# A change to a kernel

A Trainium2 kernel in Tile for eight cores. Each change is traced through the code before it is run; then its result is given, and at the end why.

## The inputs

From the reference program:

~~~python
D_MODEL = 1024
BATCH = 1
SEQ = 1024
DEPTH = 1
D_MIX = D_MODEL
W_A = D_MIX // 2
HA_HEAD_DIM = 128
HA_HEADS = W_A // HA_HEAD_DIM
W_B = D_MIX - W_A
HB_HEAD_DIM = 64
HB_HEADS = W_B // HB_HEAD_DIM
HGRN_CHUNK = 64
DECAY_LORA = max(32, int(round(1.8 * W_B ** 0.5 / 32)) * 32)
AAA_LORA = max(32, int(round(1.8 * W_B ** 0.5 / 32)) * 32)
GATE_LORA = max(32, int(round(0.6 * W_B ** 0.8 / 32)) * 32)
N_HGRN_COLS = 4 * W_A
N_RWKV_COLS = 3 * W_B + DECAY_LORA + AAA_LORA + GATE_LORA
D_IN_PROJ = N_HGRN_COLS + N_RWKV_COLS
D_FF = ((8 * D_MODEL // 3 + 255) // 256) * 256
NORM_EPS = 1e-6
RWKV_GN_EPS = 64e-5
L2_EPS = 1e-12
kernel_name = 'hybrid_hgrn2_rwkv7_macaron'
_first_inputs = setup_float32
~~~

The reference program's inputs, by name, type and shape, before any split over the cores:

~~~text
x: bfloat16 [1, 1024, 1024]
ffn1_norm: bfloat16 [1, 1024]
ffn1_w_gate: bfloat16 [1, 1024, 2816]
ffn1_w_up: bfloat16 [1, 1024, 2816]
ffn1_w_down: bfloat16 [1, 2816, 1024]
mix_norm: bfloat16 [1, 1024]
w_in: bfloat16 [1, 1024, 3744]
hgrn_lb_logits: bfloat16 [2, 512]
hgrn_out_norm: bfloat16 [1, 512]
rwkv_shift_mu: bfloat16 [1, 1696]
rwkv_w0: bfloat16 [1, 512]
rwkv_w2: bfloat16 [1, 32, 512]
rwkv_a0: bfloat16 [1, 512]
rwkv_a2: bfloat16 [1, 32, 512]
rwkv_g2: bfloat16 [1, 96, 512]
rwkv_k_k: bfloat16 [1, 512]
rwkv_k_a: bfloat16 [1, 512]
rwkv_r_k: bfloat16 [1, 8, 64]
rwkv_gn_w: bfloat16 [1, 512]
rwkv_gn_b: bfloat16 [1, 512]
w_out: bfloat16 [1, 1024, 1024]
ffn2_norm: bfloat16 [1, 1024]
ffn2_w_gate: bfloat16 [1, 1024, 2816]
ffn2_w_up: bfloat16 [1, 1024, 2816]
ffn2_w_down: bfloat16 [1, 2816, 1024]
final_norm: bfloat16 [1024]
~~~

## The kernel

This version passes the check below. Parts that the changes do not touch are left out, as marked.

~~~python
from contextlib import ExitStack
import ml_dtypes
import numpy as np
import concourse.bass as bass
import concourse.tile as tile
from concourse import mybir
_N_CORES = 8
C3 = ("core_a", "core_b", "hbm")
BF = mybir.dt.bfloat16
F32 = mybir.dt.float32
AF = mybir.ActivationFunctionType
OP = mybir.AluOpType
G8 = [list(range(8))]
EM05 = 0.6065306597126334
def input_shard_spec() -> dict[str, tuple]:
    return {
        "x": (None, C3, None),
        "ffn1_w_gate": (None, None, C3),
        "ffn1_w_up": (None, None, C3),
        "ffn1_w_down": (None, C3, None),
        "hgrn_lb_logits": (None, ("core_a", "core_b")),
        "rwkv_w0": (None, C3),
# ... lines 23 to 45 left out
def kernel(tc: tile.TileContext, ins: dict, outs: list) -> None:
    nc = tc.nc
    V, S, P, T = nc.vector, nc.scalar, nc.gpsimd, nc.tensor
    out = outs[0]
    def bc(ap, axis, n):
        a = ap.unsqueeze(axis)
        sh = list(a.shape)
        sh[axis] = n
        return a.to_broadcast(sh)
# ... lines 55 to 60 left out
    ):
        def bank():
            return pp.tile([128, 512], F32, name="b", tag="b", bufs=4)
        def hbank():
            return pp.tile([128, 512], F32, name="h", tag="h", bufs=2)
        def anybank(i):
            return hbank() if i % 3 == 2 else bank()
        tab_np = _tables()
        NT = tab_np.shape[1]
        tab = W.tile([128, NT], BF, name="tab")
# ... lines 71 to 74 left out
        mlT = [tab[:, 256 + 64 * k: 320 + 64 * k] for k in range(6)]
        msc = tab[:, 640:896]
        prow = W.tile([12, 128], BF, name="prow")
        nrow = W.tile([28, 128], BF, name="nrow")
        V.memset(prow[:], 0.0)
        w2f = W.tile([128, 128], BF, name="w2f")
        a2f = W.tile([128, 128], BF, name="a2f")
        P.memset(w2f[:], 0.0)
        P.memset(a2f[:], 0.0)
        def nrow_dma(eng, i, nm):
            eng.dma_start(out=nrow[8 * i:min(8 * i + 8, 28), :], in_=ins[nm].rearrange("o (k p) -> (o k) p", p=128))
        nrow_dma(nc.scalar, 0, "ffn1_norm")
        gcol = W.tile([128, 28], F32, name="gcol")
        nh = W.tile([128, 8], F32, name="nh")
        V.memset(nh[:], -0.5)
        x1 = W.tile([128, 1024], F32, name="x1")
        hall = W.tile([128, 8, 1032], BF, name="hall", tag="hall")
        P.memset(hall[:, :, 0:8], 0.0)
        hown = W.tile([128, 8, 136], BF, name="hown")
        wi_q = W.tile([128, 8, 128], BF, name="wi_q", tag="wi_q")
        wi_f = W.tile([128, 8, 128], BF, name="wi_f", tag="wi_f")
        wvi = W.tile([128, 8, 128], BF, name="wvi")
        wvm = W.tile([128, 8, 64], BF, name="wvm")
        muv = W.tile([128, 64], BF, name="muv")
        omv = W.tile([128, 64], F32, name="omv")
        wi_r = W.tile([128, 8, 64], BF, name="wi_r")
        wi_k = W.tile([128, 8, 64], BF, name="wi_k")
        wi_lo = W.tile([128, 8, 64], BF, name="wi_lo")
        wi_gl = W.tile([128, 8, 96], BF, name="wi_gl")
        g2 = W.tile([96, 512], BF, name="g2")
        wg2 = W.tile([128, 8, 2816], BF, name="wg2")
        wu2 = W.tile([128, 3, 2816], BF, name="wu2")
        oall = W.tile([128, 8, 128], BF, name="oall")
        orc = W.tile([128, 8, 128], BF, name="orc")
        ga = W.tile([128, 512], BF, name="ga")
        gb = W.tile([128, 512], BF, name="gb")
        small = W.tile([128, 64], F32, name="small")
        prm = W.tile([128, 24], F32, name="prm")
        rkb = W.tile([128, 1], BF, name="rkb")
        gnw = W.tile([128, 64], BF, name="gnw")
        gnb = W.tile([128, 64], BF, name="gnb")
        def rstd_of(dst, ss, n, scale, eps, scr):
            V.tensor_scalar(out=scr, in0=ss, scalar1=scale, scalar2=eps, op0=OP.mult, op1=OP.add)
            P.tensor_tensor(out=dst, in0=scr, in1=nh[:, 0:n], op=OP.pow)
        epc = W.tile([128, 4], F32, name="epc")
        for i, v in enumerate((1e-6, 64e-5, 1e-30, -0.6931471805599453)):
            V.memset(epc[:, i:i + 1], v)
        EPS = {1e-6: 0, 64e-5: 1}
        def rstd_act(dst, ss, scale, scr, eps=1e-6, after=None):
            with ExitStack() as es:
                if after is not None:
                    es.enter_context(tc.issue_after(after.ins))
                S.activation(out=scr, in_=ss, func=AF.Ln, scale=scale, bias=epc[:, EPS[eps]:EPS[eps] + 1])
                S.activation(out=dst, in_=scr, func=AF.Exp, scale=-0.5)
# ... lines 129 to 132 left out
        def wsl(c0, n, pid=None, step=0):
            a = ins["w_in"].rearrange("o (k p) n -> p (o k) n", p=128)
            if pid is None:
                return a[:, :, c0:c0 + n]
            return a[:, :, bass.ds(c0 + pid * step, n)]
        with tc.sbuf_pool(name="P1", bufs=1) as A:
            wg1 = A.tile([128, 8, 352], BF, name="wg1")
            wu1 = A.tile([128, 8, 352], BF, name="wu1")
            wd1 = A.tile([128, 3, 1024], BF, name="wd1")
            xo = A.tile([128, 1024], BF, name="xo")
# ... lines 143 to 147 left out
            wi_ga = A.tile([128, 8, 512], BF, name="wi_ga")
            wdr = ins["ffn1_w_down"]
            def load(dst, src):
                corner = dst[0:1, 0, 0:1] if len(dst.shape) == 3 else dst[0:1, 0:1]
                V.memset(corner, 0.0)
                nc.sync.dma_start(out=dst, in_=src)
            def prefetch(step):
                if step == 0:
                    load(wd1[:, 0:2, :], wdr[0, 0:256, :].rearrange("(k p) n -> p k n", p=128))
                    load(wd1[0:96, 2, :], wdr[0, 256:352, :])
                    load(wi_ga[:], wsl(1536, 512))
                elif step == 1:
                    load(wi_k[:], wsl(2560, 64, pid_s, 64))
                    load(wi_r[:], wsl(2048, 64, pid_s, 64))
                    load(wvi[:, :, 0:64], wsl(3072, 64, pid_s, 64))
                    load(wi_lo[:], wsl(3584, 64))
                    load(wi_f[:], wsl(512, 128, pid_s // 2, 128))
                    load(wi_q[:], wsl(0, 128, pid_s // 2, 128))
                    load(wvi[:, :, 64:128], wsl(1024, 64, pid_s, 64))
                    load(wi_gl[:], wsl(3648, 96))
                    load(g2[:], ins["rwkv_g2"][0])
                elif step < 4:
                    q = step - 2
                    load(wg2[:, 2 * q:2 * q + 2, :], wg2r[:, 2 * q:2 * q + 2, :])
                elif step == 6:
                    for q in (2, 3):
                        load(wg2[:, 2 * q:2 * q + 2, :], wg2r[:, 2 * q:2 * q + 2, :])
                    load(wu2[:, 0:2, :], wu2r[:, 0:2, :])
                    load(wu2[:, 2, :], wu2r[:, 2, :])
            aT = A.tile([128, 3, 1024], BF, name="aT")
            dg = A.tile([128, 128], BF, name="dg")
            def gather(src, gcol0):
                with tc.collective(replica_groups=G8, shared_outs=[hall[:]], sems=2) as cc:
                    for hh in range(2):
                        ps = bank()
                        for k4 in range(4):
                            kd = 4 * hh + k4
                            T.matmul(ps[:, k4 * 128:(k4 + 1) * 128], src[:, kd * 128:(kd + 1) * 128], dg[:], start=True, stop=True)
                        ks = slice(4 * hh, 4 * hh + 4)
                        V.tensor_tensor(out=hown[:, ks, 8:136], in0=ps[:].rearrange("p (k t) -> p k t", k=4), in1=bc(gcol[:, gcol0 + 4 * hh:gcol0 + 4 + 4 * hh], 2, 128), op=OP.mult)
                        inc = cc.remote_dma_broadcast_einops(hall[:, ks, 8:1032], hown[:, ks, 8:136], remote_sem=cc.sems[hh], repeat="R P K F -> S P K (R F)")
                        cc.wait_inc(cc.sems[hh], inc, acquire=[hall[:, ks, :]])
            S.preload_act_table_set("natural_log_exp_and_others")
            jk = A.tile([128, 1024], BF, name="jk", tag="jk", bufs=2)
# ... lines 192 to 218 left out
            def gu(ps, w, m, h, kds):
                mm = 128 if m < 2 else 96
                for kd in kds:
                    T.matmul(ps[0:mm, :], w[:, kd, m * 128:m * 128 + mm], hall[:, kd, 8 + h * 512:520 + h * 512], start=(kd == 0), stop=(kd == 7))
            def glu(pg, pu, m, h):
                mm = 128 if m < 2 else 96
                sg = A.tile([128, 512], BF, name="sg", tag="sg", bufs=2)
                si = S.activation(out=sg[0:mm, :], in_=pg[0:mm, :], func=AF.Silu)
                gi = V.tensor_tensor(out=aT[0:mm, m, h * 512:(h + 1) * 512], in0=sg[0:mm, :], in1=pu[0:mm, :], op=OP.mult)
                with tc.issue_after(gi.ins):
                    prefetch(3 * h + m)
# ... lines 230 to 241 left out
            part = A.tile([128, 8, 1024], BF, name="part")
            recv = A.tile([128, 8, 1024], BF, name="recv")
# ... lines 244 to 262 left out
            P.tensor_tensor(out=wvm[:], in0=wvi[:, :, 0:64], in1=bc(muv[:], 1, 8), op=OP.mult)
            P.tensor_tensor(out=wvi[:, :, 0:64], in0=wvi[:, :, 0:64], in1=bc(omv[:], 1, 8), op=OP.mult)
            PIECES = ((0, 512), (512, 256), (768, 256))
            ci = 0
            with tc.collective(replica_groups=G8, shared_outs=[recv[:]], sems=3) as cc:
                for pi, (c0, n) in enumerate(PIECES):
                    per = 512 // n
                    for t2 in range(8 // per):
                        ps = anybank(t2)
                        for u in range(per):
                            tt = per * t2 + u
                            for m in range(3):
                                mm = 128 if m < 2 else 96
                                T.matmul(ps[:, u * n:(u + 1) * n], aT[0:mm, m, tt * 128:(tt + 1) * 128], wd1[0:mm, m, c0:c0 + n], start=(m == 0), stop=(m == 2))
                        dst = part[:, per * t2:per * t2 + per, c0:c0 + n]
                        src = ps[:].rearrange("p (u n) -> p u n", u=per)
                        if t2 % 2 == 0:
                            S.copy(dst, src)
                        else:
                            V.tensor_copy(dst, src)
                    inc = cc.remote_dma_broadcast_einops(recv[:, :, c0:c0 + n], part[:, :, c0:c0 + n], remote_sem=cc.sems[pi], rearrange="R P S F -> S P R F")
                    cc.wait_inc(cc.sems[pi], inc, acquire=[recv[:, :, c0:c0 + n]])
            x1b = A.tile([128, 1024], BF, name="x1b")
            for pi, (c0, n) in enumerate(PIECES):
                cs = slice(c0, c0 + n)
                ps = bank()
                for r in range(8):
                    T.matmul(ps[:, 0:n], ident, recv[:, r, cs], start=(r == 0), stop=(r == 7))
                V.scalar_tensor_tensor(out=x1[:, cs], in0=ps[:, 0:n], scalar=0.5, in1=xo[:, cs], op0=OP.mult, op1=OP.add)
                jk = A.tile([128, 1024], BF, name="jk", tag="jk", bufs=2)
# ... lines 293 to 298 left out
            ps = bank()
            for kd in range(8):
                T.matmul(ps[:], hown[:, kd, 8:136], wi_ga[:, kd, :], start=(kd == 0), stop=(kd == 7))
            tga = A.tile([128, 512], F32, name="tga")
            S.activation(out=tga[:], in_=ps[:], func=AF.Tanh, scale=0.5)
            V.scalar_tensor_tensor(out=tga[:], in0=tga[:], scalar=1.0, in1=ps[:], op0=OP.add, op1=OP.mult)
            V.tensor_scalar(out=ga[:], in0=tga[:], scalar1=0.5, scalar2=None, op0=OP.mult)
        with tc.sbuf_pool(name="M", bufs=1, reuse_waits="tile") as M:
            etag = {"lox": "e0", "rn": "e0", "lw": "e1", "cP": "e2", "DI": "e2", "eX": "eX2", "oa": "ysb", "osq": "yt"}
            flat = lambda t: t[:].rearrange("p j t -> p (j t)")
            def e32(nm, shape=(8, 64)):
                return M.tile([128] + list(shape), F32, name=nm, tag=etag.get(nm, nm))
            def b1(nm):
                return M.tile([128, 8, 64], BF, name=nm, tag=nm)
            def b2(nm, tag=None, bufs=1):
                return M.tile([128, 8, 128], BF, name=nm, tag=tag or nm, bufs=bufs)
            def behind(*insts):
                st = ExitStack()
                for i in insts:
                    st.enter_context(tc.issue_after(i.ins))
                return st
            def psl(p):
                return slice(64 * p, 64 * p + 64)
            rmask = M.tile([128, 16, 64], BF, name="rmask", tag="rmask")
            P.memset(rmask[:], 1.0)
            P.memset(rmask[:, :, 0:1], 0.0)
            id64 = M.tile([128, 64], F32, name="id64")
            id64b = M.tile([128, 64], BF, name="id64b")
# ... lines 327 to 329 left out
            SC = M.tile([128, 8, 4, 64], BF, name="SC", tag="SC")
            GS = [slice(0, 4), slice(4, 8)]
            lastps = [None]
            def proj_shift(wt, halves=range(2), after=None):
                res = []
                for half in halves:
                    ps = bank()
                    o = ps[:, 0:260].rearrange("q (j t) -> q j t", j=4)
                    res.append(o)
                    for halo in range(2):
                        for kd in range(8):
                            for p in range(2):
                                if not halo:
                                    mov = hall[:, kd, 8 + 512 * half:520 + 512 * half].rearrange("q (j t) -> q j t", j=4)[:, :, psl(p)]
                                    dst = o[psl(p), :, 1:65]
                                else:
                                    st = 7 + 512 * half + 64 * p
                                    mov = hall[:, kd, st:st + 3 * 128 + 1:128].unsqueeze(2)
                                    dst = o[psl(p), :, 0:1]
                                with behind(*([after] if after is not None else [])):
                                    lastps[0] = T.matmul(dst, wt[:, kd, :], mov, start=(kd == 0), stop=(kd == 7), skip_group_check=True)
                return res
            def mix(pss, c, dst):
                om = 15 if c == 8 else 12 + c
                tmp = M.tile([128, 8, 64], F32, name="mixt", tag="mixt", bufs=2)
                for half in range(2):
                    o = pss[half]
                    hs = slice(4 * half, 4 * half + 4)
                    S.activation(out=tmp[:, hs, :], in_=o[:, :, 1:65], func=AF.Copy, scale=prm[:, om:om + 1])
                    V.scalar_tensor_tensor(out=dst[:, hs, :], in0=o[:, :, 0:64], scalar=prm[:, c:c + 1], in1=tmp[:, hs, :], op0=OP.mult, op1=OP.add)
            kx, rx = e32("kx"), e32("rx")
            lob, lot = b1("lob"), b1("lot")
            lox = e32("lox")
            mix(proj_shift(wi_lo), 8, lox)
            S.activation(out=lot[:], in_=lox[:], func=AF.Tanh)
            li = V.tensor_copy(lob[:], lox[:])
            with tc.issue_after(li.ins):
                prefetch(6)
            mix(proj_shift(wi_k), 1, kx)
            pz, pa = bank(), bank()
            T.matmul(pz[:], w2f[:], flat(lot), start=True, stop=True)
            pam = T.matmul(pa[:], a2f[:], flat(lob), start=True, stop=True)
            lw, asig = e32("lw"), e32("asig")
            S.activation(out=flat(lw), in_=pz[:], func=AF.Tanh, scale=0.5, bias=prm[:, 16:17])
            S.activation(out=flat(asig), in_=pa[:], func=AF.Tanh, scale=0.5, bias=prm[:, 17:18])
            kkr = e32("kkr")
            V.tensor_scalar(out=flat(kkr), in0=flat(kx), scalar1=prm[:, 5:6], scalar2=None, op0=OP.mult)
            sq = M.tile([128, 512], BF, name="sq", tag="sq")
            S.activation(out=sq[:], in_=flat(kx), func=AF.Square, scale=prm[:, 5:6])
            pre = tc.keep_in_program_order(S.preload_act_table_set("natural_log_exp_and_others"))
            V.tensor_scalar(out=flat(lw), in0=flat(lw), scalar1=1.0, scalar2=-0.5 * EM05, op0=OP.add, op1=OP.mult)
            cP = e32("cP")
            V.tensor_tensor_scan(out=flat(cP), data0=rmask[:, 0:8].rearrange("p j t -> p (j t)"), data1=flat(lw), initial=0.0, op0=OP.mult, op1=OP.add)
            eP, eN, eX, eC = e32("eP"), e32("eN"), e32("eX"), e32("eC")
            V.tensor_tensor(out=flat(eX), in0=flat(cP), in1=flat(lw), op=OP.subtract)
            pr_r = proj_shift(wi_r, (0,), pam)
            pss = bank()
            with behind(lastps[0]):
                ssm = T.matmul(pss[:], onesbd, sq[:], start=True, stop=True)
            pr_r += proj_shift(wi_r, (1,), ssm)
            ar = lastps[0]
            rn = e32("rn")
            with behind(pre):
                S.activation(out=flat(rn), in_=pss[:], func=AF.Ln, bias=epc[:, 2:3])
                S.activation(out=flat(rn), in_=flat(rn), func=AF.Exp, scale=-0.5)
                S.activation(out=flat(eN), in_=flat(cP), func=AF.Exp, scale=-1.0)
                S.activation(out=flat(eX), in_=flat(eX), func=AF.Exp)
                S.activation(out=flat(eP), in_=flat(cP), func=AF.Exp)
                V.tensor_tensor(out=eC[:], in0=bc(cP[:, :, 63], 2, 64), in1=cP[:], op=OP.subtract)
                elast = S.activation(out=flat(eC), in_=flat(eC), func=AF.Exp, bias=epc[:, 3:4])
            mix(pr_r, 0, rx)
            bt = e32("bt")
            AR = M.tile([128, 8, 2, 64], BF, name="AR", tag="AR")
            bh, kh, bp, kp, rk2 = (b1(n) for n in ("bh", "kh", "bp", "kp", "rk2"))
            for gs in GS:
                V.scalar_tensor_tensor(out=kkr[:, gs], in0=rn[:, gs], scalar=1e12, in1=kkr[:, gs], op0=OP.min, op1=OP.mult)
                V.scalar_tensor_tensor(out=AR[:, gs, 0, :], in0=kkr[:, gs], scalar=-1.0, in1=eX[:, gs], op0=OP.mult, op1=OP.mult)
                V.scalar_tensor_tensor(out=bt[:, gs], in0=asig[:, gs], scalar=1.0, in1=kkr[:, gs], op0=OP.add, op1=OP.mult)
                V.scalar_tensor_tensor(out=bh[:, gs], in0=bt[:, gs], scalar=0.5, in1=eN[:, gs], op0=OP.mult, op1=OP.mult)
            DI = e32("DI")
            P.tensor_tensor(out=DI[:], in0=bc(id64[:], 1, 8), in1=bc(eP[:, :, 63], 2, 64), op=OP.mult)
            msc4 = msc.rearrange("p (m t) -> p m t", m=4)
            lastmm = [None]
            def mmc(stat, mov, js, n=64):
                ps = bank()
                for p in range(2):
                    sl = psl(p)
                    for q, j in enumerate(js):
                        lastmm[0] = T.matmul(ps[sl, q * n:(q + 1) * n], stat(sl, j), mov(sl, j), start=True, stop=True, skip_group_check=True)
                return ps[:, 0:n * len(js)].rearrange("p (j t) -> p j t", t=n)
            GJ = (range(0, 4), range(4, 8))
            J8 = range(8)
            def scores_rb():
                ps = mmc(lambda sl, j: bh[sl, j, :], lambda sl, j: AR[sl, j, 1, :], J8)
                V.tensor_tensor(out=SC[:, :, 1, :], in0=ps, in1=bc(msc4[:, 1], 1, 8), op=OP.mult)
            def scores_k(g):
                ps = mmc(lambda sl, j: kh[sl, j, :], lambda sl, j: AR[sl, j].rearrange("p a t -> p (a t)"), GJ[g], 128)
                V.tensor_tensor(out=SC[:, GS[g], 2:4, :], in0=ps.rearrange("p j (m t) -> p j m t", m=2), in1=bc(msc4[:, 2:4], 1, 4), op=OP.mult)
            def tokmaj(src, dst):
                S.copy(dst, mmc(src, lambda sl, j: id64b[sl, :], J8))
            def sq64(nm, tag=None, bufs=1):
                return M.tile([128, 8, 64], BF, name=nm, tag=tag or nm, bufs=bufs)
            Tm = sq64("Tm", "TT", 2)
            Rm = sq64("Rm", "RR", 2)
            Am = [None] + [sq64(f"Am{l}", ("eN", "eX2", "bt", "k2", "kkr")[l - 1]) for l in range(1, 6)]
            for g in range(2):
                gs = GS[g]
                ps = mmc(lambda sl, j: bh[sl, j, :], lambda sl, j: AR[sl, j, 0, :], GJ[g])
                V.tensor_tensor(out=SC[:, gs, 0, :], in0=ps, in1=bc(msc4[:, 0], 1, 4), op=OP.mult)
                V.tensor_tensor(out=Rm[:, gs], in0=SC[:, gs, 0, :], in1=bc(mlT[0], 1, 4), op=OP.mult)
                V.tensor_tensor(out=Rm[:, gs], in0=Rm[:, gs], in1=bc(id64b[:], 1, 4), op=OP.add)
                pt = mmc(lambda sl, j: Rm[sl, j], lambda sl, j: id64b[sl, :], GJ[g])
                S.copy(Tm[:, gs], pt)
                V.tensor_tensor(out=Am[1][:, gs], in0=SC[:, gs, 0, :], in1=bc(mlT[1], 1, 4), op=OP.mult)
            V.tensor_tensor(out=AR[:, :, 1, :], in0=rx[:], in1=eP[:], op=OP.mult)
            V.tensor_scalar(out=flat(asig), in0=flat(asig), scalar1=prm[:, 6:7], scalar2=prm[:, 18:19], op0=OP.mult, op1=OP.add)
            k2 = e32("k2")
            V.tensor_tensor(out=flat(k2), in0=flat(kx), in1=flat(asig), op=OP.mult)
            V.scalar_tensor_tensor(out=flat(kh), in0=flat(k2), scalar=0.5, in1=flat(eN), op0=OP.mult, op1=OP.mult)
            for l in range(2, 6):
                (V if l == 2 else P).tensor_tensor(out=Am[l][:], in0=SC[:, :, 0, :], in1=bc(mlT[l], 1, 8), op=OP.mult)
            P.tensor_tensor(out=flat(bp), in0=flat(bt), in1=flat(eC), op=OP.mult)
            P.tensor_tensor(out=flat(kp), in0=flat(k2), in1=flat(eC), op=OP.mult)
            P.tensor_tensor(out=flat(rk2), in0=flat(rx), in1=flat(k2), op=OP.mult)
            def proj(wt, half):
                ps = hbank()
                for kd in range(8):
                    with behind(ar):
                        T.matmul(ps[:], wt[:, kd, :], hall[:, kd, 8 + 512 * half:8 + 512 * half + 512], start=(kd == 0), stop=(kd == 7))
                return ps[:]
            hg = M.tile([128, 4, 16, 64], F32, name="hg", tag="hg")
            thf, lf, hb, qs = hg[:, 0], hg[:, 1], hg[:, 2], hg[:, 3]
            fl = lambda t: t.rearrange("p n t -> p (n t)")
            HSL = [slice(0, 8), slice(8, 16)]
            for half in range(2):
                ps = proj(wi_f, half)
                with behind(elast):
                    S.activation(out=fl(thf[:, HSL[half]]), in_=ps, func=AF.Tanh, scale=-0.5)
            RH = M.tile([128, 8, 2, 64], BF, name="RH", tag="kx")
            bpt, kpt = b1("bpt"), b1("kpt")
            cb = M.tile([128, 8], F32, name="cb")
            bon = e32("yt")
            anc = {}
            def level(l, Tm, Rm):
                Xp = sq64("Xp", "Xp", 2)
                T2 = sq64("Tm", "TT", 2) if l < 5 else None
                R2 = sq64("Rm", "RR", 2)
                for g in range(2):
                    px = mmc(lambda sl, j: Am[l][sl, j], lambda sl, j: Tm[sl, j], GJ[g])
                    anc[l, "V"] = V.tensor_tensor(out=Xp[:, GS[g]], in0=px, in1=bc(id64b[:], 1, 4), op=OP.add)
                if l < 5:
                    for g in range(2):
                        pt = mmc(lambda sl, j: Rm[sl, j], lambda sl, j: Xp[sl, j], GJ[g])
                        S.copy(T2[:, GS[g]], pt)
                for g in range(2):
                    pr = mmc(lambda sl, j: Xp[sl, j], lambda sl, j: Rm[sl, j], GJ[g])
                    anc[l, "P"] = lastmm[0]
                    anc[l, "A"] = S.copy(R2[:, GS[g]], pr)
                return T2, R2
            Tm, Rm = level(1, Tm, Rm)
            for half in range(2):
                ps = proj(wi_q, half)
                tq = M.tile([128, 512], F32, name="tq", tag="mixt", bufs=2)
                with behind(elast):
                    tl = S.activation(out=tq[:], in_=ps, func=AF.Tanh, scale=0.5)
                V.scalar_tensor_tensor(out=fl(qs[:, HSL[half]]), in0=tq[:], scalar=1.0, in1=ps, op0=OP.add, op1=OP.mult)
            P.tensor_copy(hown[:, :, 7:8], hall[:, :, bass.ds(pid_g * 128 + 7, 1)])
            ps = hbank()
            for kd in range(8):
                with behind(ar):
                    T.matmul(ps[0:96, 0:129], wi_gl[:, kd, :], hown[:, kd, 7:136], start=(kd == 0), stop=(kd == 7))
            gl = M.tile([96, 128], F32, name="gl")
            glb = M.tile([96, 128], BF, name="glb")
            S.activation(out=gl[:], in_=ps[0:96, 1:129], func=AF.Copy, scale=prm[0:96, 22:23])
            V.scalar_tensor_tensor(out=gl[:], in0=ps[0:96, 0:128], scalar=prm[0:96, 11:12], in1=gl[:], op0=OP.mult, op1=OP.add)
            with behind(tl):
                tl = S.activation(out=gl[:], in_=gl[:], func=AF.Tanh, scale=0.5)
            P.tensor_scalar(out=glb[:], in0=gl[:], scalar1=0.5, scalar2=0.5, op0=OP.mult, op1=OP.add)
            with behind(tl):
                pre2 = S.preload_act_table_set("natural_log_exp_and_others")
            tokmaj(lambda sl, j: AR[sl, j, 0], RH[:, :, 1, :])
            Tm, Rm = level(2, Tm, Rm)
            vti = b2("vti")
            vt, vi = vti[:, :, 0:64], vti[:, :, 64:128]
            for g in range(2):
                ps = hbank()
                for j4 in range(4):
                    t0 = 8 + 128 * (4 * g + j4)
                    for kd in range(8):
                        with behind(ar):
                            T.matmul(ps[:, j4 * 128:(j4 + 1) * 128], hall[:, kd, t0:t0 + 128], wvi[:, kd, :], start=(kd == 0), stop=False, skip_group_check=True)
                        with behind(ar):
                            T.matmul(ps[:, j4 * 128:j4 * 128 + 64], hall[:, kd, t0 - 1:t0 + 127], wvm[:, kd, :], start=False, stop=(kd == 7), skip_group_check=True)
                S.copy(vti[:, 4 * g:4 * g + 4, :], ps[:].rearrange("p (j t) -> p j t", j=4))
            for g in range(2):
                scores_k(g)
            Tm, Rm = level(3, Tm, Rm)
            V.tensor_copy(RH[:, :, 0, :], mmc(lambda sl, j: SC[sl, j, 2, :], lambda sl, j: vt[sl, j], J8))
            scores_rb()
            tokmaj(lambda sl, j: bp[sl, j], bpt[:])
            Tm, Rm = level(4, Tm, Rm)
            tokmaj(lambda sl, j: kp[sl, j], kpt[:])
            V.tensor_copy(cb[:], mmc(lambda sl, j: rk2[sl, j, :], lambda sl, j: rkb[sl, :], J8, 1).rearrange("p j t -> p (j t)"))
            P.tensor_tensor(out=bon[:], in0=vt, in1=bc(cb[:], 2, 64), op=OP.mult)
            P.tensor_tensor(out=bon[:], in0=bon[:], in1=bc(gnb[:], 1, 8), op=OP.add)
            Tm, Rm = level(5, Tm, Rm)
            UZ = M.tile([128, 8, 2, 64], BF, name="UZ", tag="rx")
            for g in range(2):
                pu = mmc(lambda sl, j: Rm[sl, j], lambda sl, j: RH[sl, j].rearrange("p a t -> p (a t)"), GJ[g], 128)
                S.copy(UZ[:, GS[g]].rearrange("p j a t -> p j (a t)"), pu)
            MT, ST = b1("MT"), b1("ST")
            QT = sq64("QT", "asig")
            P.memset(ST[0:64, 0, :], 0.0)
            V.tensor_tensor(out=MT[:], in0=mmc(lambda sl, j: UZ[sl, j, 1], lambda sl, j: bpt[sl, j], J8), in1=DI[:], op=OP.add)
            pn = pp.tile([128, 2, 512], F32, name="pn", tag="pn", bufs=1)
            for p in range(2):
                sl, so = psl(p), psl(1 - p)
                for j in range(8):
                    T.matmul(pn[so, p, j * 64:(j + 1) * 64], bpt[sl, j], UZ[sl, j, 0], start=(j == 0), stop=False, skip_group_check=True)
                    T.matmul(pn[so, p, j * 64:(j + 1) * 64], kpt[sl, j], vt[sl, j], start=False, stop=False, skip_group_check=True)
            with tc.high_priority():
                for n in range(15):
                    j, p = n // 2, n % 2
                    sl, so = psl(p), psl(1 - p)
                    T.matmul(pn[so, p, j * 64:(j + 1) * 64], MT[sl, j], ST[sl, j], start=False, stop=True, skip_group_check=True)
                    V.tensor_copy(ST[so, (n + 1) // 2, :], pn[so, p, j * 64:(j + 1) * 64])
            V.tensor_tensor(out=QT[:], in0=mmc(lambda sl, j: UZ[sl, j, 1], lambda sl, j: SC[sl, j, 1, :], J8), in1=AR[:, :, 1, :], op=OP.add)
            st = M.tile([128, 6, 8], F32, name="st")
            ysb = e32("ysb")
            ysq = M.tile([128, 4, 64], F32, name="ysq", tag="sq")
            for g in range(2):
                gs = GS[g]
                py = bank()
                for j4 in range(4):
                    for sl in (psl(0), psl(1)):
                        j = 4 * g + j4
                        o = py[sl, j4 * 64:(j4 + 1) * 64]
                        T.matmul(o, SC[sl, j, 1, :], UZ[sl, j, 0], start=True, stop=False, skip_group_check=True)
                        T.matmul(o, SC[sl, j, 3, :], vt[sl, j], start=False, stop=False, skip_group_check=True)
                        T.matmul(o, QT[sl, j, :], ST[sl, j], start=False, stop=True, skip_group_check=True)
                yv = py[:, 0:256].rearrange("p (j t) -> p j t", j=4)
                V.tensor_reduce(out=st[:, 0, gs], in_=yv, axis=mybir.AxisListType.X, op=OP.add)
                V.tensor_scalar(out=st[:, 1, gs], in0=st[:, 0, gs], scalar1=1.0 / 64, scalar2=None, op0=OP.mult)
                V.tensor_tensor(out=ysb[:, gs], in0=yv, in1=bc(st[:, 1, gs], 2, 64), op=OP.subtract)
                S.activation(out=ysq[:], in_=ysb[:, gs], func=AF.Square)
                V.tensor_reduce(out=st[:, 2, gs], in_=ysq[:], axis=mybir.AxisListType.X, op=OP.add)
                rstd_act(st[:, 4, gs], st[:, 2, gs], 1.0 / 64, st[:, 3, gs], eps=64e-5, after=pre2)
                V.tensor_tensor(out=ysb[:, gs], in0=ysb[:, gs], in1=bc(gnw[:], 1, 4), op=OP.mult)
                V.tensor_tensor(out=ysb[:, gs], in0=ysb[:, gs], in1=bc(st[:, 4, gs], 2, 64), op=OP.mult)
                V.tensor_tensor(out=oall[:, gs, 64:128], in0=ysb[:, gs], in1=bon[:, gs], op=OP.add)
            with behind(pre2, anc[1, "V"]):
                hex_ = M.tile([128, 3, 16], F32, name="hex")
                qh = M.tile([128, 16, 64], BF, name="qh", tag="qh")
                khh = M.tile([128, 16, 64], BF, name="khh", tag="khh")
                for hs in HSL:
                    S.activation(out=fl(lf[:, hs]), in_=fl(thf[:, hs]), func=AF.Ln, scale=prm[:, 20:21], bias=prm[:, 21:22])
                    V.tensor_tensor_scan(out=fl(hb[:, hs]), data0=rmask[:, hs].rearrange("p n t -> p (n t)"), data1=fl(lf[:, hs]), initial=0.0, op0=OP.mult, op1=OP.add)
                    S.activation(out=fl(thf[:, hs]), in_=fl(thf[:, hs]), func=AF.Identity, scale=prm[:, 19:20], bias=prm[:, 19:20])
                    V.tensor_copy(hex_[:, 0, hs], hb[:, hs, 32])
                    V.tensor_copy(hex_[:, 1, hs], hb[:, hs, 63])
                    V.tensor_tensor(out=hex_[:, 2, hs], in0=hb[:, hs, 63], in1=hb[:, hs, 32], op=OP.subtract)
                    P.tensor_tensor(out=hb[:, hs], in0=hb[:, hs], in1=bc(hex_[:, 0, hs], 2, 64), op=OP.subtract)
                    S.activation(out=fl(lf[:, hs]), in_=fl(hb[:, hs]), func=AF.Exp, scale=-1.0)
                    S.activation(out=fl(hb[:, hs]), in_=fl(hb[:, hs]), func=AF.Exp)
                    P.tensor_tensor(out=fl(khh[:, hs]), in0=fl(thf[:, hs]), in1=fl(lf[:, hs]), op=OP.mult)
                    V.scalar_tensor_tensor(out=fl(qh[:, hs]), in0=fl(qs[:, hs]), scalar=0.5, in1=fl(hb[:, hs]), op0=OP.mult, op1=OP.mult)
                S.activation(out=hex_[:], in_=hex_[:], func=AF.Exp)
            with behind(anc[2, "P"], anc[2, "V"]):
                ktm = b2("ktm")
                for g in range(2):
                    ps = hbank()
                    for j4 in range(4):
                        j = 4 * g + j4
                        T.matmul(ps[:, j4 * 128:(j4 + 1) * 128], khh[:, 2 * j:2 * j + 2, :].rearrange("p n t -> p (n t)"), ident, start=True, stop=True, skip_group_check=True)
                    S.copy(ktm[:, GS[g]], ps[:].rearrange("p (j t) -> p j t", j=4))
                SH = sq64("SH")
                P.memset(SH[:, :, 0:32], 0.0)
                ps = hbank()
                for j in range(8):
                    for p in range(2):
# ... lines 610 to 613 left out
                psv = ps[:].rearrange("p (j t) -> p j t", j=8)
                V.tensor_tensor(out=SH[:, :, 32:64], in0=psv[:, :, 32:64], in1=bc(msc[:, 96:128], 1, 8), op=OP.mult)
                for rs in (slice(0, 32), slice(64, 96)):
                    V.tensor_tensor(out=SH[rs, :, 0:32], in0=psv[rs, :, 0:32], in1=bc(msc[rs, 64:96], 1, 8), op=OP.mult)
            with behind(anc[3, "P"], anc[3, "V"]):
                us = hg[:, 0].rearrange("p a b -> p (a b)").rearrange("p (v n) -> p v n", n=16)
                dm = hg[:, 1].rearrange("p a b -> p (a b)").rearrange("p (v n) -> p v n", n=16)
                sc_ = hg[:, 3].rearrange("p a b -> p (a b)").rearrange("p (v n) -> p v n", n=16)
                P.tensor_copy(dm, bc(hex_[:, 1, :], 1, 64))
                P.memset(dm[:, :, 0:1], 0.0)
                for p in range(2):
                    sl = psl(p)
                    pu = hbank()
                    for j in range(8):
                        T.matmul(pu[:, j * 64:(j + 1) * 64], ktm[sl, j, :], vi[sl, j], start=True, stop=True, skip_group_check=True)
                    V.tensor_tensor(out=us[:, :, p:16:2].rearrange("p v j -> p j v"), in0=pu[:].rearrange("p (j v) -> p j v", j=8), in1=bc(hex_[:, 2, p:16:2], 2, 64), op=OP.mult)
                sp = M.tile([128, 16, 64], BF, name="sp", tag="sp")
                for v in (slice(0, 32), slice(32, 64)):
                    V.tensor_tensor_scan(out=fl(sc_[:, v]), data0=fl(dm[:, v]), data1=fl(us[:, v]), initial=0.0, op0=OP.mult, op1=OP.add)
                    P.tensor_tensor(out=sp[:, 1:16, v], in0=sc_[:, v, 0:15].rearrange("p v n -> p n v"), in1=bc(hex_[:, 0, 1:16], 2, 32), op=OP.mult)
                P.memset(sp[:, 0, :], 0.0)
            with behind(anc[5, "P"]):
                po = hbank()
                for p in range(2):
                    sl = psl(p)
                    for j in range(8):
                        T.matmul(po[sl, j * 64:(j + 1) * 64], SH[sl, j, :], vi[sl, j], start=(j == 0), stop=False, skip_group_check=True)
                for p in range(2):
                    for j in range(8):
                        T.matmul(po[psl(p), j * 64:(j + 1) * 64], qh[:, 2 * j + p], sp[:, 2 * j + p], start=False, stop=True, skip_group_check=True)
                S.copy(oall[:, :, 0:64], po[:].rearrange("p (j t) -> p j t", j=8))
            ps = hbank()
            T.matmul(ps[:], glb[:], g2[:], start=True, stop=True)
            S.copy(gb[:], ps[:])
            with tc.collective(replica_groups=G8, shared_outs=[orc[:]], sems=2) as cc:
                for a in range(2):
                    cs = slice(64 * a, 64 * a + 64)
                    inc = cc.remote_dma_broadcast_einops(orc[:, :, cs], oall[:, :, cs], remote_sem=cc.sems[a], rearrange="R P S F -> S P R F")
                    cc.wait_inc(cc.sems[a], inc, acquire=[orc[:, :, cs]])
            CH = 1024
            wo = []
            for k, (pl, tg, nb) in enumerate([(M, "e0", 1), (M, "e1", 1), (M, "eP", 1), (M, "eC", 1), (M, "mixt", 2), (M, "mixt", 2), (W, "wi_q", 1), (W, "wi_f", 1)]):
                t = pl.tile([128, CH], BF, name=f"wo{k}", tag=tg, bufs=nb)
                nc.sync.dma_start(out=t[:], in_=woutr[:, k, :])
                wo.append(t)
            hl = W.tile([128, 8256], BF, name="hl", tag="hall")
# ... lines 660 to 664 left out
            def late_wd(k0, tags):
                for q, (tg, nb) in enumerate(tags):
                    k = k0 + q
                    wd[k] = M.tile([128, CH], BF, name=f"wd{k}", tag=tg, bufs=nb)
                    nc.sync.dma_start(out=wd[k][:], in_=wd2r[:, k, :])
            late_wd(0, [("eN", 1), ("eX2", 1), ("bt", 1), ("k2", 1), ("kkr", 1), ("Xp", 2), ("Xp", 2), ("TT", 2), ("TT", 2), ("RR", 2), ("RR", 2)])
            hgl = M.tile([128, 8192], BF, name="hgl", tag="hg")
# ... lines 672 to 679 left out
            scl = M.tile([128, 4096], BF, name="scl", tag="SC")
# ... lines 681 to 684 left out
            s2 = M.tile([128, 4, 8], F32, name="s2")
# ... lines 686 to 724 left out
            for c in range(6):
# ... lines 726 to 730 left out
                sg = M.tile([128, 512], F32, name="sg2", tag=("ysb", "yt")[c % 2])
                S.activation(out=sg[:, 0:n], in_=pg[:, 0:n], func=AF.Silu, scale=rs2)
                act = M.tile([128, 512], BF, name="act", tag=K1[2 * c])
# ... lines 734 to 737 left out
                at = M.tile([128, 4, 128], BF, name="at", tag=K1[2 * c + 1])
# ... lines 739 to 750 left out
            og = W.tile([128, 8, 1024], BF, name="og", tag="hall")
# ... lines 752 to 762 left out
~~~

## The check

Each version is built for the chip and then run in the instruction-level simulator with its race detector on. The run must end, and the outputs must be finite and agree with the reference within bounds. A version can fail by a data race, a semaphore race, a deadlock, NaN or inf, wrong values, a read of memory that it has not written, or a refusal by the build. The simulator fills memory that was never written with NaN and refuses most reads of bytes that still belong to an earlier tile. Tile gives a tile its slot at its first write; tiles of one tag take their slots in the order in which the code first writes them, while other ready work may be reordered; a deadlock over slots is found when the kernel is built.

## Change 1, to the kernel above

~~~diff
--- before.py
+++ after.py
@@ -357,6 +357,16 @@
                     hs = slice(4 * half, 4 * half + 4)
                     S.activation(out=tmp[:, hs, :], in_=o[:, :, 1:65], func=AF.Copy, scale=prm[:, om:om + 1])
                     V.scalar_tensor_tensor(out=dst[:, hs, :], in0=o[:, :, 0:64], scalar=prm[:, c:c + 1], in1=tmp[:, hs, :], op0=OP.mult, op1=OP.add)
+            def proj(wt, half, after):
+                ps = hbank()
+                for kd in range(8):
+                    with behind(after):
+                        lastps[0] = T.matmul(ps[:], wt[:, kd, :], hall[:, kd, 8 + 512 * half:8 + 512 * half + 512], start=(kd == 0), stop=(kd == 7))
+                return ps[:]
+            hg = M.tile([128, 4, 16, 64], F32, name="hg", tag="hg")
+            thf, lf, hb, qs = hg[:, 0], hg[:, 1], hg[:, 2], hg[:, 3]
+            fl = lambda t: t.rearrange("p n t -> p (n t)")
+            HSL = [slice(0, 8), slice(8, 16)]
             kx, rx = e32("kx"), e32("rx")
             lob, lot = b1("lob"), b1("lot")
             lox = e32("lox")
@@ -365,7 +375,10 @@
             li = V.tensor_copy(lob[:], lox[:])
             with tc.issue_after(li.ins):
                 prefetch(6)
-            mix(proj_shift(wi_k), 1, kx)
+            pr_k = proj_shift(wi_k)
+            ka = lastps[0]
+            mix(pr_k, 1, kx)
+            fps = [proj(wi_f, 0, ka)]
             pz, pa = bank(), bank()
             T.matmul(pz[:], w2f[:], flat(lot), start=True, stop=True)
             pam = T.matmul(pa[:], a2f[:], flat(lob), start=True, stop=True)
@@ -382,11 +395,11 @@
             V.tensor_tensor_scan(out=flat(cP), data0=rmask[:, 0:8].rearrange("p j t -> p (j t)"), data1=flat(lw), initial=0.0, op0=OP.mult, op1=OP.add)
             eP, eN, eX, eC = e32("eP"), e32("eN"), e32("eX"), e32("eC")
             V.tensor_tensor(out=flat(eX), in0=flat(cP), in1=flat(lw), op=OP.subtract)
-            pr_r = proj_shift(wi_r, (0,), pam)
             pss = bank()
-            with behind(lastps[0]):
+            with behind(pam):
                 ssm = T.matmul(pss[:], onesbd, sq[:], start=True, stop=True)
-            pr_r += proj_shift(wi_r, (1,), ssm)
+            fps.append(proj(wi_f, 1, ssm))
+            pr_r = proj_shift(wi_r, range(2), lastps[0])
             ar = lastps[0]
             rn = e32("rn")
             with behind(pre):
@@ -397,15 +410,20 @@
                 S.activation(out=flat(eP), in_=flat(cP), func=AF.Exp)
                 V.tensor_tensor(out=eC[:], in0=bc(cP[:, :, 63], 2, 64), in1=cP[:], op=OP.subtract)
                 elast = S.activation(out=flat(eC), in_=flat(eC), func=AF.Exp, bias=epc[:, 3:4])
+            for half in range(2):
+                with behind(elast):
+                    S.activation(out=fl(thf[:, HSL[half]]), in_=fps[half], func=AF.Tanh, scale=-0.5)
             mix(pr_r, 0, rx)
             bt = e32("bt")
             AR = M.tile([128, 8, 2, 64], BF, name="AR", tag="AR")
             bh, kh, bp, kp, rk2 = (b1(n) for n in ("bh", "kh", "bp", "kp", "rk2"))
+            bhi = None
             for gs in GS:
-                V.scalar_tensor_tensor(out=kkr[:, gs], in0=rn[:, gs], scalar=1e12, in1=kkr[:, gs], op0=OP.min, op1=OP.mult)
-                V.scalar_tensor_tensor(out=AR[:, gs, 0, :], in0=kkr[:, gs], scalar=-1.0, in1=eX[:, gs], op0=OP.mult, op1=OP.mult)
-                V.scalar_tensor_tensor(out=bt[:, gs], in0=asig[:, gs], scalar=1.0, in1=kkr[:, gs], op0=OP.add, op1=OP.mult)
-                V.scalar_tensor_tensor(out=bh[:, gs], in0=bt[:, gs], scalar=0.5, in1=eN[:, gs], op0=OP.mult, op1=OP.mult)
+                with behind(*([bhi] if bhi is not None else [])):
+                    V.scalar_tensor_tensor(out=kkr[:, gs], in0=rn[:, gs], scalar=1e12, in1=kkr[:, gs], op0=OP.min, op1=OP.mult)
+                    V.scalar_tensor_tensor(out=bt[:, gs], in0=asig[:, gs], scalar=1.0, in1=kkr[:, gs], op0=OP.add, op1=OP.mult)
+                    V.scalar_tensor_tensor(out=AR[:, gs, 0, :], in0=kkr[:, gs], scalar=-1.0, in1=eX[:, gs], op0=OP.mult, op1=OP.mult)
+                    bhi = V.scalar_tensor_tensor(out=bh[:, gs], in0=bt[:, gs], scalar=0.5, in1=eN[:, gs], op0=OP.mult, op1=OP.mult)
             DI = e32("DI")
             P.tensor_tensor(out=DI[:], in0=bc(id64[:], 1, 8), in1=bc(eP[:, :, 63], 2, 64), op=OP.mult)
             msc4 = msc.rearrange("p (m t) -> p m t", m=4)
@@ -440,31 +458,9 @@
                 V.tensor_tensor(out=Rm[:, gs], in0=Rm[:, gs], in1=bc(id64b[:], 1, 4), op=OP.add)
                 pt = mmc(lambda sl, j: Rm[sl, j], lambda sl, j: id64b[sl, :], GJ[g])
                 S.copy(Tm[:, gs], pt)
-                V.tensor_tensor(out=Am[1][:, gs], in0=SC[:, gs, 0, :], in1=bc(mlT[1], 1, 4), op=OP.mult)
-            V.tensor_tensor(out=AR[:, :, 1, :], in0=rx[:], in1=eP[:], op=OP.mult)
-            V.tensor_scalar(out=flat(asig), in0=flat(asig), scalar1=prm[:, 6:7], scalar2=prm[:, 18:19], op0=OP.mult, op1=OP.add)
-            k2 = e32("k2")
-            V.tensor_tensor(out=flat(k2), in0=flat(kx), in1=flat(asig), op=OP.mult)
-            V.scalar_tensor_tensor(out=flat(kh), in0=flat(k2), scalar=0.5, in1=flat(eN), op0=OP.mult, op1=OP.mult)
+                anc0 = V.tensor_tensor(out=Am[1][:, gs], in0=SC[:, gs, 0, :], in1=bc(mlT[1], 1, 4), op=OP.mult)
             for l in range(2, 6):
                 (V if l == 2 else P).tensor_tensor(out=Am[l][:], in0=SC[:, :, 0, :], in1=bc(mlT[l], 1, 8), op=OP.mult)
-            P.tensor_tensor(out=flat(bp), in0=flat(bt), in1=flat(eC), op=OP.mult)
-            P.tensor_tensor(out=flat(kp), in0=flat(k2), in1=flat(eC), op=OP.mult)
-            P.tensor_tensor(out=flat(rk2), in0=flat(rx), in1=flat(k2), op=OP.mult)
-            def proj(wt, half):
-                ps = hbank()
-                for kd in range(8):
-                    with behind(ar):
-                        T.matmul(ps[:], wt[:, kd, :], hall[:, kd, 8 + 512 * half:8 + 512 * half + 512], start=(kd == 0), stop=(kd == 7))
-                return ps[:]
-            hg = M.tile([128, 4, 16, 64], F32, name="hg", tag="hg")
-            thf, lf, hb, qs = hg[:, 0], hg[:, 1], hg[:, 2], hg[:, 3]
-            fl = lambda t: t.rearrange("p n t -> p (n t)")
-            HSL = [slice(0, 8), slice(8, 16)]
-            for half in range(2):
-                ps = proj(wi_f, half)
-                with behind(elast):
-                    S.activation(out=fl(thf[:, HSL[half]]), in_=ps, func=AF.Tanh, scale=-0.5)
             RH = M.tile([128, 8, 2, 64], BF, name="RH", tag="kx")
             bpt, kpt = b1("bpt"), b1("kpt")
             cb = M.tile([128, 8], F32, name="cb")
@@ -486,9 +482,18 @@
                     anc[l, "P"] = lastmm[0]
                     anc[l, "A"] = S.copy(R2[:, GS[g]], pr)
                 return T2, R2
+            with behind(anc0):
+                V.tensor_tensor(out=AR[:, :, 1, :], in0=rx[:], in1=eP[:], op=OP.mult)
+                V.tensor_scalar(out=flat(asig), in0=flat(asig), scalar1=prm[:, 6:7], scalar2=prm[:, 18:19], op0=OP.mult, op1=OP.add)
+                k2 = e32("k2")
+                V.tensor_tensor(out=flat(k2), in0=flat(kx), in1=flat(asig), op=OP.mult)
+                V.scalar_tensor_tensor(out=flat(kh), in0=flat(k2), scalar=0.5, in1=flat(eN), op0=OP.mult, op1=OP.mult)
+            P.tensor_tensor(out=flat(bp), in0=flat(bt), in1=flat(eC), op=OP.mult)
+            P.tensor_tensor(out=flat(kp), in0=flat(k2), in1=flat(eC), op=OP.mult)
+            P.tensor_tensor(out=flat(rk2), in0=flat(rx), in1=flat(k2), op=OP.mult)
             Tm, Rm = level(1, Tm, Rm)
             for half in range(2):
-                ps = proj(wi_q, half)
+                ps = proj(wi_q, half, ar)
                 tq = M.tile([128, 512], F32, name="tq", tag="mixt", bufs=2)
                 with behind(elast):
                     tl = S.activation(out=tq[:], in_=ps, func=AF.Tanh, scale=0.5)
@@ -509,6 +514,9 @@
                 pre2 = S.preload_act_table_set("natural_log_exp_and_others")
             tokmaj(lambda sl, j: AR[sl, j, 0], RH[:, :, 1, :])
             Tm, Rm = level(2, Tm, Rm)
+            for g in range(2):
+                scores_k(g)
+            Tm, Rm = level(3, Tm, Rm)
             vti = b2("vti")
             vt, vi = vti[:, :, 0:64], vti[:, :, 64:128]
             for g in range(2):
@@ -521,9 +529,6 @@
                         with behind(ar):
                             T.matmul(ps[:, j4 * 128:j4 * 128 + 64], hall[:, kd, t0 - 1:t0 + 127], wvm[:, kd, :], start=False, stop=(kd == 7), skip_group_check=True)
                 S.copy(vti[:, 4 * g:4 * g + 4, :], ps[:].rearrange("p (j t) -> p j t", j=4))
-            for g in range(2):
-                scores_k(g)
-            Tm, Rm = level(3, Tm, Rm)
             V.tensor_copy(RH[:, :, 0, :], mmc(lambda sl, j: SC[sl, j, 2, :], lambda sl, j: vt[sl, j], J8))
             scores_rb()
             tokmaj(lambda sl, j: bp[sl, j], bpt[:])
@@ -552,7 +557,7 @@
                     j, p = n // 2, n % 2
                     sl, so = psl(p), psl(1 - p)
                     T.matmul(pn[so, p, j * 64:(j + 1) * 64], MT[sl, j], ST[sl, j], start=False, stop=True, skip_group_check=True)
-                    V.tensor_copy(ST[so, (n + 1) // 2, :], pn[so, p, j * 64:(j + 1) * 64])
+                    S.copy(ST[so, (n + 1) // 2, :], pn[so, p, j * 64:(j + 1) * 64])
             V.tensor_tensor(out=QT[:], in0=mmc(lambda sl, j: UZ[sl, j, 1], lambda sl, j: SC[sl, j, 1, :], J8), in1=AR[:, :, 1, :], op=OP.add)
             st = M.tile([128, 6, 8], F32, name="st")
             ysb = e32("ysb")
~~~

### Trace

1. The hunks, in the diff's order.
 - a: `proj` moves up and takes `after`. It uses tag "h" (bufs=2) and sets `lastps`. The views of `hg` move up too.
 - b: `ka` is taken after `proj_shift(wi_k)`, and `fps[0]` is issued on an "h" bank.
 - c: `pss` goes behind `pam`, `fps[1]` behind `ssm`, and both halves of `pr_r` after `fps[1]`.
 - d: the Tanh into `thf` moves behind `elast`, reading `fps`.
 - e: the `kkr/bt/AR/bh` group is reordered, and the second trip goes behind `bhi`.
 - f: `anc0` names the write of `Am[1]`. The AR row 1, asig, k2 and kh block, and bp/kp/rk2, leave their place.
 - g: the old `proj` and wi_f loop go.
 - h: that block returns after `level` is defined, its V part under `behind(anc0)`. `wi_q` passes `ar`.
 - i: `scores_k` and level 3 move ahead of `vti`.
 - j: the ST copy moves from V to S.

2. Hunks a, b, c: can banks or order stall? Tag "b" has 4 slots and "h" has 2; `pn` is [128,2,512] F32, 4096 bytes per partition, two banks, so 4+2+2 = 8 banks. `pr_k` holds two "b" banks, `pz` and `pa` two more, then `pss` and the two `pr_r` banks reuse released ones. The readers of `pr_k` (the `mix` of kx) and of `pz`, `pa` (two Tanh) wait on nothing later. `fps[0]` and `fps[1]` fill the two "h" slots until their Tanh.
 The PE edges run wi_k, `fps[0]`; `pam`, `ssm`, `fps[1]`, `pr_r`. All point forward. `ssm` reads `sq`, which comes from `kx`. None of `elast`'s chain needs an "h" bank. No cycle here.

3. Hunk d: who writes what the moved Tanh reads? `fps[half]` is written in full by eight matmuls, kd=0 with start and kd=7 with stop, over 512 F32 = 2048 bytes, one bank. `wi_f` is loaded in `prefetch(1)`, and `hall` is already used by the earlier projections. `hg` has its own tag, whose next user is `hgl`, much later. The scale -0.5 is unchanged. This closes.

4. Hunk e: does the new order of V ops break data? `bt` reads `asig` and the scaled `kkr`; AR row 0 reads `kkr` and `eX`; neither writes what the other reads. Trip 0 covers j 0..3, trip 1 covers 4..7, and trip 1 follows trip 0's `bh`. The inputs `rn`, `eX`, `eN` come from S before. Nothing returns to trip 0.

5. Hunk f with h: which slots do the `Am` tiles take? `Am = [None] + [sq64(f"Am{l}", ("eN", "eX2", "bt", "k2", "kkr")[l - 1]) ...]`, so Am1 is on tag "eN", Am2 "eX2", Am3 "bt", Am4 "k2", Am5 "kkr", each with bufs=1. The pool M has bufs=1. `e32("eN")` has no entry in `etag`, so its tag is "eN" as well: one slot holds eN and then Am1.
 The accessors of eN are the S Exp that writes it, the two `bh` ops, and `V.scalar_tensor_tensor(out=flat(kh), in0=flat(k2), scalar=0.5, in1=flat(eN), ...)`. The slot is released only after all of them.

6. Question: can Am1 obtain that slot? Its first write is at g=0, `Am[1][:, 0:4]`, on V. It needs the release of eN, so it needs `kh` to have run. Before the change `kh` stood after this write in the text but carried no edge to it: its inputs kx, asig, eN were ready, so `kh` could be scheduled first as other ready work.
 Now `kh` is traced inside `with behind(anc0):`. `anc0` is assigned in both trips and ends as the g=1 write of `Am[1][:, 4:8]`. `issue_after` gives each V instruction of the block an edge from it, and `kh` is a V instruction.
 The chain is therefore: `kh` after `anc0`; `anc0` writes Am1, which needs the "eN" slot; the slot needs eN's release; that release needs `kh`. It is a closed circle, with no other slot to take. Nothing in the g=0 trip escapes it, since the g=0 write already waits for the same release.

7. Is the circle real if eN's last reader were another op? `kh` takes `flat(eN)` of the same tile object made by `eP, eN, eX, eC = e32("eP"), ...`; no second tile named eN is made in the printed lines between. The `behind` helper simply enters `tc.issue_after(i.ins)`. The edge stands.

8. Tag "k2": Am4's write, `P.tensor_tensor(out=Am[4][:] ...)` in the l loop, now precedes in the text the first write of `e32("k2")`. Tiles of one tag are first written in code order, so Am4 takes the slot and k2 waits for Am4's release, that is for level 4's `px` matmuls. `kh` needs k2, and `scores_k` needs `kh`. `scores_k` takes "b" banks ahead of level 3's and level 4's banks in code order, so level 4 cannot have its banks before `scores_k` has been written. This is a second circle: k2, Am4 release, level 4, `scores_k`, `kh`, k2. In the earlier text k2 was written before Am4, so this circle is also new.

9. Tag "bt": Am3 waits for `bp` on P, which reads `bt` and `eC` and has no `anc0` edge, so it can go ahead. Tag "kkr": the readers of kkr are the `kkr`, AR and bt ops of the GS loop, all early. Tag "eX2": eX is last read by AR row 0. These three close.

10. `scores_k` reads kh and AR; it writes SC columns 2:4, of which column 2 is read later by RH row 0 and column 3 by the `py` matmul. Level 3 does not read `vti`. Data order is kept.

11. Hunk j: `S.copy(ST[so, ...], pn[...])` reads PSUM F32 and writes SBUF BF. ScalarE may read PSUM and write SBUF, and the Trainium skill's PSUM page forbids only GpSimd and DMA there. For n=0 the matmul writes pn[64:128, 0, 0:64] and the copy reads the same bytes; n=14 gives p=0, j=7, and ST index 7. The dependency remains between T and S, so it holds.

12. Weighing. Data, banks and operands of the moved parts hold. The "eN" circle of step 6 is there on every schedule, since the new edge and the slot wait contradict each other outright. The "k2" circle of step 8 gives the same kind of failure. Both arise in the allocation of slots, before any simulated value exists, so no race or wrong value is met earlier. The forecast is that the build finds the deadlock.

Verdict before the run: it deadlocks (chance of passing: 3 in 100).

### Result

The version deadlocked.

~~~text
concourse.bass_interp.DeadlockException: Deadlock detected!
Tile wd16_1957 (needed by I-1958, InstDMACopy from kernel.py::674) is waiting for a slot of tag 'rmask' of pool 'M' (bufs=1); all of that tag's slots are held by rmask_581.
Tile wd20_1965 (needed by I-1966, InstDMACopy from kernel.py::674) is waiting for a slot of tag 'SH' of pool 'M' (bufs=1); all of that tag's slots are held by SH_1791.
Tile Am1_889 (needed by I-916, InstTensorTensor from kernel.py::461) is waiting for a slot of tag 'eN' of pool 'M' (bufs=1); all of that tag's slots are held by eN_774.
Tile wo2_1904 (needed by I-1905, InstDMACopy from kernel.py::662) is waiting for a slot of tag 'eP' of pool 'M' (bufs=1); all of that tag's slots are held by eP_773.
Tile wo3_1906 (needed by I-1907, InstDMACopy from kernel.py::662) is waiting for a slot of tag 'eC' of pool 'M' (bufs=1); all of that tag's slots are held by eC_776.
Tile wd1_1921 (needed by I-1922, InstDMACopy from kernel.py::674) is waiting for a slot of tag 'eX2' of pool 'M' (bufs=1); all of that tag's slots are held by Am2_890.
Tile wd2_1923 (needed by I-1924, InstDMACopy from kernel.py::674) is waiting for a slot of tag 'bt' of pool 'M' (bufs=1); all of that tag's slots are held by Am3_891.
Tile wd4_1927 (needed by I-1928, InstDMACopy from kernel.py::674) is waiting for a slot of tag 'kkr' of pool 'M' (bufs=1); all of that tag's slots are held by Am5_893.
Tile hgl_1941 (needed by I-1942, InstDMACopy from kernel.py::678) is waiting for a slot of tag 'hg' of pool 'M' (bufs=1); all of that tag's slots are held by hg_590.
Tile scl_1945 (needed by I-1946, InstDMACopy from kernel.py::686) is waiting for a slot of tag 'SC' of pool 'M' (bufs=1); all of that tag's slots are held by SC_589.
Tile wd14_1953 (needed by I-1954, InstDMACopy from kernel.py::674) is waiting for a slot of tag 'e2' of pool 'M' (bufs=1); all of that tag's slots are held by DI_885.
[cut]
~~~

## Trying a fix

Step 6 found it: `Am1_889`, needed by I-916, waits for tag 'eN', held by `eN_774`. Step 8's circle over "k2" needs curing too; the printed part of the message does not name that tag. `Am1` and `Am4` need slots already vacated: "e1" after `lw`, "e0" after `rn`.

~~~diff
--- before.py
+++ after.py
@@ -450,5 +450,5 @@
             Tm = sq64("Tm", "TT", 2)
             Rm = sq64("Rm", "RR", 2)
-            Am = [None] + [sq64(f"Am{l}", ("eN", "eX2", "bt", "k2", "kkr")[l - 1]) for l in range(1, 6)]
+            Am = [None] + [sq64(f"Am{l}", ("e1", "eX2", "bt", "e0", "kkr")[l - 1]) for l in range(1, 6)]
             for g in range(2):
                 gs = GS[g]
~~~

`lw` is last read by the subtraction into `eX`, `rn` by the `kkr` operations; neither waits for `anc0`. `kh` may then follow `Am1`, and `k2` no longer waits for level 4. Each 1024-byte tile fits its 2048-byte slot, so no space is added. `wo0` and `wo1` now wait for levels 4 and 1, which need neither. A circle over banks that the build had not reached is the remaining risk; none shows in the printed lines. Chance of passing: 84 in 100.

The patched version passed the check.

The run confirms that the retagged version builds and passes; it was not run on a chip. The patch cures both circles and keeps the `anc0` edge. It gives up the chance to load `wo0` before level 4 has read `Am[4]`, and `wo1` before level 1 has read `Am[1]`. No run tested either tag entry alone, so the need for the second rests on code order.

## Why change 1 failed

The deciding rule comes from Tile's release scheme: a slot is freed only after every accessor of its tile, so an edge that puts a tile's last reader behind the first write of the slot's next tile cannot be met. The edge stands in the code and only the slot half appears in the message. Before the change `kh` also stood after that write in the text, but without the edge, so it could be scheduled first as other ready work.

For the second circle the rule is the order of first writes within a tag. Before the change `k2` was written ahead of `Am[4]` in the code.

On a chip. The build stops while the instructions are being ordered, so no program exists and nothing reaches a chip.

The trace in hindsight. Step 6 decided it. It is wrong where it lists "its inputs kx, asig, eN were ready": the code has `kh` read `k2` and `eN`, and `k2` is made from `kx` and `asig`. The circle does not depend on this.

Step 8's second circle follows from the code order of first writes in the tags "k2" and "b", but the printed part of the message does not name it, and no run shows it alone.

Step 9 is supported: the message shows the slots "eX2", "bt" and "kkr" granted to `Am` tiles.

One side remark is false. Step 11 says that the PSUM page "forbids only GpSimd and DMA there", but that page's access table denies TensorE a read as well. ScalarE may read, so the copy stays legal. The failing build stops before that copy is run; the patched version keeps it and passes.

To carry over. When a change adds an ordering edge that holds any accessor of a tile behind another instruction, check that this instruction neither writes the tile that must take the same slot next nor waits for that tile's first write.
